# A change to a kernel

A Trainium2 kernel in raw Bass. Each change is traced through the code before it is run; then its result is given, and at the end why.

## The inputs

From the reference program:

~~~python
D_MODEL = 1024
BATCH = 1
SEQ = 256
DEPTH = 2
PLE_DIM = 256
N_HEADS = 16
HEAD_DIM = 64
ATT_DIM = N_HEADS * HEAD_DIM
NSA_KV_HEADS = 4
NSA_KV_DIM = NSA_KV_HEADS * HEAD_DIM
CMP_BLOCK = 32
CMP_STRIDE = 16
CMP_HIDDEN = 256
SEL_BLOCK = 64
SEL_TOPN = 16
WINDOW = 512
NSA_Q_BLOCK = 64
NSA_PROJ = ATT_DIM + 6 * NSA_KV_DIM + 3 * N_HEADS
MOBA_KV_HEADS = 4
MOBA_KV_DIM = MOBA_KV_HEADS * HEAD_DIM
MOBA_BLOCK = 256
MOBA_TOPK = 3
MOBA_Q_BLOCK = 16
N_GROUPS = 4
EXPERTS_PER_GROUP = 8
N_EXPERTS = N_GROUPS * EXPERTS_PER_GROUP
TOPK_IN_GROUP = 2
D_EXPERT = 128
NORM_EPS = 1e-6
FORCED_SCORE = 1e9
DEPTH_2 = 4
N_MIXERS = 3
N_SUB = 3
D_FF = 2816
MACARON_W = 0.5
N_A = (DEPTH_2 + 2) // 3
N_B = (DEPTH_2 + 1) // 3
N_C = DEPTH_2 // 3
N_A_VRES = max(N_A - 1, 0)
RW_HEAD = 64
RW_HEADS = D_MODEL // RW_HEAD
RW_DECAY_LORA = max(32, int(round(1.8 * D_MODEL ** 0.5 / 32)) * 32)
RW_AAA_LORA = max(32, int(round(1.8 * D_MODEL ** 0.5 / 32)) * 32)
RW_GN_EPS = 64e-5
MB_GROUPS = 8
def setup_inputs(seed=0):
    out = dict(first_inputs(seed))
    for name, value in second_inputs(seed + 1).items():
        if name != "x":
            out[name + "_2"] = value
    return out
def setup_inputs(seed=0):
    import zlib
    import numpy as np
    out = dict(_drawn_inputs(seed))
    spreads = {}
    factors = {'a_ck_pos': 3.877,
     'k_norm_shared': 2.956,
     'b_q_norm': 2.739,
     'moe_b_expert': 2.916,
     'rw_w1_2': 8.0,
     'rw_w2_2': 8.0,
     'rw_a0_2': 8.0,
     'rw_k_k_2': 4.356,
     'rw_k_a_2': 4.149,
     'rw_ln_w_2': 7.653,
     'rw_ln_b_2': 8.0,
     'rw_v0_2': 8.0,
     'rw_v1_2': 3.424,
     'rw_v2_2': 3.397,
     'mb_conv_b_2': 8.0,
     'mb_D_2': 5.038,
     'mb_norm_g_2': 5.744,
     'sw_q_norm_2': 8.0,
     'sw_k_norm_2': 8.0,
     'sw_sinks_2': 200.0}
    for name, (base, spread) in spreads.items():
        noise = np.random.default_rng([zlib.crc32(name.encode()), seed]).standard_normal(out[name].shape)
        drawn = base * np.exp(spread * noise) if base else spread * noise
        out[name] = jnp.asarray(drawn.astype(out[name].dtype))
    for name, factor in factors.items():
        out[name] = (out[name] * factor).astype(out[name].dtype)
    return out
~~~

## The kernel

This version passes the check below. Parts that the changes do not touch are left out, as marked.

~~~python
from contextlib import ExitStack
import itertools
import numpy as np
import concourse.bass as bass
import concourse.mybir as mybir
from concourse.alu_op_type import AluOpType as ALU
F32 = mybir.dt.float32
FR = mybir.dt.float32r
I32 = mybir.dt.int32
ACT = mybir.ActivationFunctionType
AX = mybir.AxisListType
T = 256
D = 1024
KD = 8
# ... lines 15 to 77 left out
class Layout:
# ... lines 79 to 91 left out
    def fill(self, inputs):
        small = np.zeros((128, self.cols), np.float32)
        for at, rows, cols, fn in self.params:
            a = np.asarray(fn(inputs))
            assert a.shape == (rows, cols), (a.shape, rows, cols)
            small[:rows, at:at + cols] = a
        flat = np.empty((self.size,), np.float32)
        for at, rows, cols, fn in self.chunks:
            a = np.asarray(fn(inputs))
            assert a.shape == (rows, cols), (a.shape, rows, cols)
            flat[at:at + rows * cols] = a.reshape(-1)
        return small, flat
# ... lines 104 to 147 left out
class Signal:
    def __init__(self, sem):
        self.sem, self.count, self.value, self.counted = sem, 0, {}, False
    def up(self, *events, by=1):
        self.count += by
        for event in events:
            self.value[event] = self.count
        return self.sem, by
# ... lines 156 to 158 left out
    def last(self):
        return self.sem, self.count
class Uncounted:
    def then_inc(self, sem, by):
        return self
class Engine:
    def __init__(self, real, identity):
        self.real, self.identity, self.seen = real, identity, {}
    def wait_ge(self, sem, value):
        if self.real is not None and value > self.seen.get(sem.name, 0):
            self.real.wait_ge(sem, value)
            self.seen[sem.name] = value
    def tt(self, out, a, b, op):
        return self.real.tensor_tensor(out, a, b, op) if self.real else Uncounted()
    def ts(self, out, a, s1, s2, op0, op1=None):
        if not self.real:
            return Uncounted()
        if op1 is None:
            return self.real.tensor_scalar(out, a, s1, None, op0)
        return self.real.tensor_scalar(out, a, s1, s2, op0, op1)
    def stt(self, out, a, s, b, op0, op1):
        if not self.real:
            return Uncounted()
        return self.real.scalar_tensor_tensor(out=out, in0=a, scalar=s, in1=b, op0=op0, op1=op1)
# ... lines 183 to 189 left out
    def copy(self, out, a):
        return self.real.tensor_copy(out, a) if self.real else Uncounted()
    def fill(self, out, value):
        return self.real.memset(out, value) if self.real else Uncounted()
    def recip(self, out, a):
        return self.real.reciprocal(out, a) if self.real else Uncounted()
    def red(self, out, a, op):
        return self.real.tensor_reduce(out, a, AX.X, op) if self.real else Uncounted()
    def act(self, out, a, func, bias=0.0, scale=1.0, accum=None):
        if not self.real:
            return Uncounted()
        return self.real.activation(out, a, func, bias=bias, scale=scale, accum_out=accum)
    def mm(self, out, l, r, start, stop, skip=False):
        if not self.real:
            return Uncounted()
        return self.real.matmul(out, l, r, start=start, stop=stop, skip_group_check=skip)
# ... lines 206 to 219 left out
        self.by, self.old, self.after = by, old, after
# ... lines 221 to 230 left out
        self.st, self.name, self.kt, self.groups = st, name, kt, groups
# ... lines 232 to 236 left out
def build_program(nc, stop=None):
# ... lines 238 to 242 left out
    def sb(name, cols, dt=F32, rows=128):
        return ctx.enter_context(nc.sbuf_tensor(name, [rows, cols], dt))
# ... lines 245 to 248 left out
    product, scored, turned, summed, small = (signal(n) for n in ("product", "scored", "turned", "summed", "small"))
    w_hi, x_hi, a_out, a_step = (signal(n) for n in ("w_hi", "x_hi", "a_out", "a_step"))
    w_lo_v, x_lo, v_out, x_new, v_ada, v_step = (
        signal(n) for n in ("w_lo_v", "x_lo", "v_out", "x_new", "v_ada", "v_step"))
# ... lines 253 to 255 left out
    xT = sb("xT", 2048)
    hT = sb("hT", 2048)
    sq = sb("sq", 2048)
    vfirst = sb("vfirst", 2048)
    prm = sb("prm", L.cols)
    cst = sb("cst", NC)
    ones = sb("ones", 256)
    mods = sb("mods", 288)
    cact = sb("cact", 8)
# ... lines 265 to 270 stand in the diff
    dl = sb("dl", 32)
    WK = 23 * 1024 - 64
    with nc.sbuf_tensor("wk", [128, WK], F32) as region:
# ... lines 274 to 294 left out
    ident = C("ident")
    X3, H3, Q3 = (v3(t, 0, 8, T) for t in (xT, hT, sq))
# ... lines 297 to 318 left out
        def take(self, e, key, *freed):
            i = self.ids[self.at % len(self.ids)]
            self.at += 1
            return self.hold(e, i, key, *freed)
# ... lines 323 to 327 left out
    bk = Banks()
    def bank(*key):
        return pb[where.get(key, 0)]
# ... lines 331 to 398 left out
        def take(self, n):
            early = []
            if len(self.ahead) < n:
                early = self.more(max(n, len(self.slots)) - len(self.ahead))
            out = self.ahead[:n]
            del self.ahead[:n]
            return out, early
# ... lines 406 to 448 left out
        e.mm(out, w[0], x[0], start, False, skip=True)
        e.mm(out, w[0], x[1], False, False, skip=True)
        return e.mm(out, w[1], x[0], False, stop, skip=True)
# ... lines 452 to 469 left out
    def squares_dve(e, lin, dst, at=0):
        for g in lin.groups:
            split_lo_v(e, g.due)
            for m in g.ms:
                e.wait_ge(*product[lin.st, lin.name, m])
                e.copy(dst[:, at + m, :], bank(lin.st, lin.name, m)[:, 0:T]).then_inc(*v_out.up((lin.st, lin.name, m)))
# ... lines 476 to 500 left out
    def gated_dve(e, lin, l):
        for g in lin.groups:
            split_lo_v(e, g.due if g is not lin.groups[-1] else early(lin.st + 1))
            for m in g.ms:
                e.wait_ge(*product[lin.st, lin.name, m])
                e.stt(X3[:, m, :], bank(lin.st, lin.name, m)[:, 0:T], mod(l, 1, 2, m), X3[:, m, :], ALU.mult,
                      ALU.add).then_inc(*x_new.up((lin.st, m), (lin.st, lin.name, m)))
    def newton(e, out, a, b, c, *events):
        e.wait_ge(*v_step.last)
        e.ts(out.bitcast(I32), a.bitcast(I32), -0.5, RSQRT_MAGIC, ALU.mult, ALU.add).then_inc(*v_step.up())
        e.ts(b, a, -0.5, None, ALU.mult).then_inc(*v_step.up())
        for n in range(3):
            e.wait_ge(*v_step.last)
            e.tt(c, out, out, ALU.mult).then_inc(*v_step.up())
            e.wait_ge(*v_step.last)
            e.tt(c, c, b, ALU.mult).then_inc(*v_step.up())
            e.wait_ge(*v_step.last)
            e.stt(out, c, 1.5, out, ALU.add, ALU.mult).then_inc(*v_step.up(*(events if n == 2 else ())))
    def norm_act(e, st):
# ... lines 520 to 558 stand in the diff
                    e.wait_ge(*x_lo[st, "kv", k])
                e.stt(H3[:, k, :], X3[:, k, :], gain(k), rsb[:, :], ALU.mult, ALU.mult).then_inc(
                    *v_step.up((st, tag, "h", k)))
# ... lines 562 to 565 left out
    def scaled_act(e, st, tag, hi):
        for k in range(KD):
# ... lines 568 to 571 left out
    def adaln_gains_dve(e, st, l, s):
        e.wait_ge(*v_ada["mods", 24 * (l + 1) - 1])
        e.ts(gs[:, 0:8], mods[:, l * 72 + s * 24 + 8:l * 72 + s * 24 + 16], 1.0, None, ALU.add).then_inc(*v_step.up())
# ... lines 575 to 581 stand in the diff
                e.stt(H3[:, k, :], X3[:, k, :], gs[:, k:k + 1], rsb[:, :], ALU.mult, ALU.mult).then_inc(
                    *v_step.up((st, "h", k)))
            if halves and k > 0:
                e.wait_ge(*x_hi[st, "h", k - 1])
                e.stt(Hl[:, k - 1, :], H3[:, k - 1, :], mod(l, s, 0, k - 1), Hh[:, k - 1, :], ALU.add,
                      ALU.subtract).then_inc(*x_lo.up((st, "h", k - 1)))
    def adaln_act(e, st, l, s, dst):
        e.wait_ge(*v_ada["mods", 24 * (l + 1) - 1])
        for k in range(KD):
            e.wait_ge(*v_step[st, "h", k])
            e.act(dst[:, k, :], H3[:, k, :], ACT.Identity, bias=mod(l, s, 0, k)).then_inc(*x_hi.up((st, "h", k)))
# ... lines 593 to 601 left out
    def ada_act(e, i, st):
# ... lines 603 to 605 left out
        if i:
            e.wait_ge(*summed["ada", i - 1])
        e.wait_ge(*landed(ada[i][2]))
        for n in range(2):
            e.act(ada_acc[:, n * 384:(n + 1) * 384], w[:, n, :], ACT.Copy, scale=cact[:, n:n + 1]).then_inc(
                *a_step.up(("ada", i, n)))
    def ada_dve(e, i):
        w = ada[i][2].dst.rearrange("p (k n) -> p k n", k=8)
        acc = [ada_acc[:, n * 384:(n + 1) * 384] for n in range(2)]
        for k in range(2, 8):
# ... lines 616 to 619 left out
            e.stt(acc[k % 2], w[:, k, :], cact[:, k:k + 1], acc[k % 2], ALU.mult, ALU.add).then_inc(
# ... lines 621 to 623 left out
    def ada_pe(e, i):
        ps = bk.take(e, ("ada", i), (v_ada, ("mods", i)))
# ... lines 626 to 628 left out
        ins.then_inc(*summed.up(("ada", i)))
    def ada_mods_dve(e, i):
        l, c, _ = ada[i]
        e.wait_ge(*summed["ada", i])
# ... lines 633 to 639 left out
        s.st = st
# ... lines 641 to 645 left out
        g.st, g.units, g.first, g.pieces, g.ada, g.summed = st, units, first, [], {}, {}
# ... lines 647 to 673 left out
    def glu_pe(e, g, ready, hooks=(), cw=None):
        st = g.st
# ... lines 676 to 698 left out
        def spread(u):
# ... lines 700 to 702 left out
            e.mm(ps[:, 0:T], row_spread(u, 32), cw, True, True).then_inc(*summed.up(key))
# ... lines 704 to 730 left out
        st = g.st
# ... lines 732 to 761 left out
        st = g.st
# ... lines 763 to 806 left out
        ps = bk.take(e, (key, "sum"), (v_step, (key, "sum")))
# ... lines 808 to 812 left out
    def head_var_dve(e, key, base, n, mult, add, op1=ALU.add):
        e.wait_ge(*summed[key, "sum"])
        e.wait_ge(*v_step.last)
        ps = bank(key, "sum")[base:base + 16, 0:n]
# ... lines 817 to 821 left out
        ps = bk.take(e, (key, "spread", k), freed)
# ... lines 823 to 829 left out
        def __init__(self, h, q, k, bias, v, sink=None, gate=None, first=True, last=True, extra=(), q_key=None, k_key=None,
                     ready=()):
# ... lines 832 to 901 left out
    def attention_dve(e, st, units, off, bias_ready=None):
# ... lines 903 to 949 left out
    def nsa(st):
# ... lines 951 to 972 left out
        bias = [wk[:, 4192 + h * 384:4192 + (h + 1) * 384] for h in range(16)]
# ... lines 974 to 1007 left out
        def pe(e):
# ... lines 1009 to 1039 left out
            head_spread_pe(e, (st, "kc"), 0, hr[0:16, 0:60], 0, 60, (st, "kc root"), (v_out, ((st, "kc"), "unit", 0)))
            head_sums_pe(e, (st, "q"), 0, Q3, T, 8, lambda k: (a_step, (st, "q", k)))
# ... lines 1042 to 1044 left out
            for k in range(8):
                head_spread_pe(e, (st, "q"), k, hr[0:16, :], 0, T, (st, "qk root"), (v_out, ((st, "q"), "unit", k)))
            for k in range(4):
                head_spread_pe(e, (st, "k"), k, hr[32:48, :], 32, T, (st, "qk root"), (v_out, ((st, "k"), "unit", k)))
# ... lines 1049 to 1064 left out
                        ins = e.tp(ps[0:15, j * 128:(j + 1) * 128], c3[:, h4 * 4 + j, :])
                    ins.then_inc(*turned.up((st, "pc", qb, h4)))
            attention_pe(e, st, units, a_off)
# ... lines 1068 to 1074 stand in the diff
                pos = pc(f"{name}_pos", 0, 16)
                for grp in l_win[name].groups:
                    split_lo_v(e, grp.due)
# ... lines 1078 to 1089 left out
            e.copy(kcT[:, 0, :], bank(st, "kc", 0)[:, 0:60]).then_inc(*v_out.up((st, "kc", 0)))
            head_var_dve(e, (st, "kc"), 0, 60, 1 / 64, 1e-6)
            newton(e, hr[0:16, 0:60], nv[0:16, 0:60], nm[0:16, 0:60], nt[0:16, 0:60], (st, "kc root"))
            e.wait_ge(*product[st, "vc"])
            e.copy(vc, bank(st, "vc")[0:15, 0:256]).then_inc(*v_out.up((st, "vc")))
# ... lines 1095 to 1098 left out
            newton(e, hr[0:48, :], nv[0:48, :], nm[0:48, :], nt[0:48, :], (st, "qk root"))
# ... lines 1100 to 1104 left out
            for qb in range(2):
# ... lines 1106 to 1113 left out
                e.wait_ge(*v_step.last)
                e.ts(mx, mx, -1e20, None, ALU.max).then_inc(*v_step.up())
                e.wait_ge(*v_step.last)
# ... lines 1117 to 1120 left out
                e.wait_ge(*v_step.last)
                e.ts(sm, sm, 1e-30, None, ALU.max).then_inc(*v_step.up())
                e.wait_ge(*v_step.last)
                e.recip(sm, sm).then_inc(*v_step.up())
                e.wait_ge(*v_step.last)
                e.wait_ge(*a_out[st, "gate", qb])
                e.tt(sm, sm, gts[:, qb, :].rearrange("p (h b) -> p b h", b=3)[:, 0, :], ALU.mult).then_inc(*v_step.up())
                e.wait_ge(*v_step.last)
                e.tt(c3, c3, sm.unsqueeze(2).to_broadcast([128, 16, 15]), ALU.mult).then_inc(*v_step.up((st, "cmp", qb)))
                for h4 in range(4):
                    e.wait_ge(*turned[st, "pc", qb, h4])
                    e.copy(pct[:, h4 * 4:h4 * 4 + 4, qb * 128:(qb + 1) * 128],
                           bank(st, "pc", qb, h4)[0:15, 0:512].rearrange("p (h t) -> p h t", t=128)).then_inc(
                        *v_out.up((st, "pc", qb, h4)))
            attention_dve(e, st, units, a_off, (st, "bias"))
            split_lo_v(e, w_out.first)
            residual_dve(e, l_out)
# ... lines 1138 to 1143 stand in the diff
            for n in range(2):
                squares_act(e, l_k[n], kT[:, 2 * n:2 * n + 2], ksq[:, 2 * n:2 * n + 2])
            for name in ("ck", "cv"):
                for m in range(2):
                    e.wait_ge(*product[st, name + "1", m])
                    e.act(hid[name][:, m, :], bank(st, name + "1", m)[:, 0:60], ACT.Gelu_apprx_tanh).then_inc(
                        *a_out.up((st, name + "1", m)))
            e.wait_ge(*v_out[st, "kc", 0])
            e.act(csq[:, 0, :], kcT[:, 0, :], ACT.Square).then_inc(*a_step.up((st, "kc", 0)))
            squares_act(e, l_q, qT, Q3)
            tokens_act(e, "gate", gts, 48, ACT.Sigmoid)
            tokens_act(e, "vS", vS, 256, ACT.Copy)
            for qb in range(2):
                if qb == 0:
                    tokens_act(e, "vW", vW, 256, ACT.Copy)
                e.wait_ge(*v_step[st, "cdiff", qb])
                e.act(cs, cs, ACT.Exp).then_inc(*a_step.up((st, "cexp", qb)))
            attention_act(e, st, units, a_off)
            split_hi(e, w_out.first)
            last_hi(e, l_out)
        def pool(e):
            split_lo_g(e, w.first)
            alibi_pool(e, st, bias)
# ... lines 1167 to 1171 left out
    def grouped(st, slots_in, w_kv, w_q, x_kv, t_kv, x_q, t_q, a_off, w_o, slots_out, early, gains, bias, sinks, bias_ready):
# ... lines 1173 to 1222 left out
        def act(e):
            squares_act(e, l_k, kT, ksq)
            squares_act(e, l_q, qT, Q3)
            for tb in range(2):
                e.wait_ge(*product[st, "v", tb])
                if tb == 0:
                    e.wait_ge(*summed[(st, "k"), "sum"])
                e.act(vv[:, tb, :], bank(st, "v", tb)[:, 0:256], ACT.Copy).then_inc(*a_out.up((st, "v", tb)))
            split_hi(e, w_out.first)
            attention_act(e, st, units, a_off)
            last_hi(e, l_out)
# ... lines 1234 to 1241 left out
    def moba(st):
        S = stage(st)
        offs = [3072, 3456] + [8192 + h * 384 for h in range(14)]
        bias = [wk[:, o:o + 384] for o in offs]
        A = grouped(st, (6, 7), lambda I: np.asarray(I["w_kv_shared"]), lambda I: np.asarray(I["b_w_q"])[0], in_hx, "kv",
                    in_hz, "q", 8192 + 14 * 384, lambda I: np.asarray(I["b_w_out"])[0], (7, 6, 5, 4, 3, 2), 1,
                    ("b_q", "k_shared"), lambda h: bias[h], None, (st, "bias"))
        def pe(e):
# ... lines 1250 to 1256 stand in the diff
            A.dve(e)
# ... lines 1258 to 1263 stand in the diff
        def pool(e):
            alibi_pool(e, st, bias)
            A.pool(e)
        S.pe, S.dve, S.act, S.pool = pe, dve, act, pool
    def swa(st, l):
# ... lines 1269 to 1272 left out
                    lambda h: pc("sinks", h), None)
        def pe(e):
            norm_pe(e, st)
# ... lines 1276 to 1288 stand in the diff
            A.pool(e)
        S.pe, S.dve, S.act, S.pool = pe, dve, act, pool
    def moe(st, l, slot0, after):
# ... lines 1292 to 1299 left out
        def take(n):
            nonlocal o
            o += n
            a = sq[:, o - n:o]
            return a.rearrange("p (b n) -> p b n", b=2)
# ... lines 1305 to 1318 left out
        def pe(e):
            def norm_and_logits():
# ... lines 1321 to 1324 left out
                ins.then_inc(*summed.up((st, "var")))
# ... lines 1326 to 1328 left out
                ins.then_inc(*summed.up((st, "lg")))
# ... lines 1330 to 1342 left out
        def first_max(e, src, n, mx, eq, cum, oh, event):
            e.red(flat(mx), src, ALU.max).then_inc(*v_step.up())
            e.wait_ge(*v_step.last)
            e.tt(eq, src, across(mx, n), ALU.is_equal).then_inc(*v_step.up())
            e.wait_ge(*v_step.last)
# ... lines 1348 to 1350 left out
            e.wait_ge(*v_step.last)
            e.stt(oh, cum, 1.0, eq, ALU.is_equal, ALU.mult).then_inc(*v_step.up((st, event)))
            e.wait_ge(*v_step[st, event])
        def choose(e):
# ... lines 1355 to 1360 left out
            e.wait_ge(*v_step.last)
            e.recip(gw, gw).then_inc(*v_step.up())
# ... lines 1363 to 1367 left out
            e.wait_ge(*v_step.last)
            e.red(el_, p4, ALU.add).then_inc(*v_step.up())
            e.wait_ge(*v_step.last)
            first_max(e, el_, 8, m1, eq1, cum1, oh1, "first")
            e.stt(el2, oh1, -3e38, el_, ALU.mult, ALU.add).then_inc(*v_step.up())
            e.wait_ge(*v_step.last)
# ... lines 1374 to 1376 left out
            e.ts(den, e2, 1.0, None, ALU.add).then_inc(*v_step.up())
            e.wait_ge(*v_step.last)
            e.recip(den, den).then_inc(*v_step.up())
            e.wait_ge(*v_step.last)
            e.tt(den, den, gw, ALU.mult).then_inc(*v_step.up())
            c4 = cw.rearrange("p b (g e) -> p b g e", g=4)
            for b in range(2):
                e.stt(wgt[:, b, :], oh2[:, b, :], e2[:, b], oh1[:, b, :], ALU.mult, ALU.add).then_inc(*v_step.up())
                e.wait_ge(*v_step.last)
                e.ts(wgt[:, b, :], wgt[:, b, :], den[:, b], None, ALU.mult).then_inc(*v_step.up())
                e.wait_ge(*v_step.last)
# ... lines 1388 to 1390 left out
        def dve(e):
            for k in range(KD):
                e.ts(H3[:, k, :], X3[:, k, :], gain(k), None, ALU.mult).then_inc(*v_step.up((st, "h", k)))
# ... lines 1394 to 1396 left out
            def norm_and_logits():
                split_lo_v(e, G_.pieces[1])
                e.wait_ge(*summed[st, "var"])
                e.wait_ge(*v_step.last)
                e.ts(nv[:, :], bank(st, "var")[:, 0:T], 1.0 / D, 1e-6, ALU.mult, ALU.add).then_inc(*v_step.up((st, "var")))
                newton(e, rsb[:, :], nv[:, :], nm[:, :], nt[:, :], (st, "rs"))
                e.wait_ge(*v_step[st, "rs"])
                e.wait_ge(*summed[st, "lg"])
                e.tt(lgT, bank(st, "lg")[0:36, 0:T], rsb[0:36, :], ALU.mult).then_inc(*v_out.up((st, "lg")))
                e.wait_ge(*v_out[st, "lg"])
                e.ts(lgT, lgT, pc(f"moe_b{l}", 0, 1, 36), None, ALU.add).then_inc(*v_step.up((st, "lgT")))
            def logits_by_token():
                e.wait_ge(*turned[st, "lgt"])
                e.copy(lg, bank(st, "lgt")[:, 0:72].rearrange("p (b n) -> p b n", b=2)).then_inc(*v_out.up((st, "lgt")))
                split_lo_v(e, G_.pieces[2])
                choose(e)
            def weights_by_expert():
                e.wait_ge(*turned[st, "cwt"])
                e.tt(cwT, bank(st, "cwt")[0:32, 0:T], rsb[0:32, :], ALU.mult).then_inc(*v_out.up((st, "cwT")))
# ... lines 1416 to 1418 left out
        def act(e):
            for k in range(KD):
                e.wait_ge(*x_new[st - 1, 7])
                e.act(Hh[:, k, :], X3[:, k, :], ACT.Copy, scale=gain(k)).then_inc(*x_hi.up((st, "h", k)))
            def norm_and_logits():
                split_hi(e, G_.pieces[1])
            def logits_by_token():
                split_hi(e, G_.pieces[2])
                for name, a in (("ge", ge), ("e2", e2)):
                    e.wait_ge(*v_step[st, name])
                    e.act(a, a, ACT.Exp).then_inc(*a_step.up((st, name)))
            glu_act(e, G_, (norm_and_logits, logits_by_token, lambda: None), True)
        def pool(e):
            for k in range(KD):
                e.wait_ge(*x_new[st - 1, k])
                e.tt(Q3[:, k, :], X3[:, k, :], X3[:, k, :], ALU.mult).then_inc(*g_step.up((st, "square", k)))
            glu_pool(e, G_)
        S.pe, S.dve, S.act, S.pool = pe, dve, act, pool
    def ffn(st, l, s, w, slot0, after=None):
# ... lines 1438 to 1444 left out
        def pe(e):
            norm_pe(e, st)
# ... lines 1447 to 1453 stand in the diff
                *v_step.up((st, "half")))
            def finish(m, ps):
                e.wait_ge(*v_step[st, "half"])
                e.stt(X3[:, m, :], ps, gs[:, 8 + m:9 + m], X3[:, m, :], ALU.mult, ALU.add).then_inc(*x_new.up((st, m)))
# ... lines 1458 to 1463 stand in the diff
            glu_pool(e, G_)
        S.pe, S.dve, S.act, S.pool = pe, dve, act, pool
    def ple(st, l):
# ... lines 1467 to 1469 left out
        w = Weights(st, range(8), None, (D, D, lambda I, n0, n1: np.asarray(I["ple_w_gate"])[l][:, n0:n1]),
                    (D, 256, lambda I, n0, n1: np.asarray(I["ple_w_proj"])[l][:, n0:n1]), ahead=4)
        S.first = w.first
        l_gate, l_proj = w.lin("gate"), w.lin("proj")
        def pe(e):
            norm_pe(e, st)
            lin_pe(e, l_gate, in_hx, lambda c: (x_lo, (st, "h", c)), a_out)
# ... lines 1477 to 1483 stand in the diff
            for g in l_proj.groups:
                split_lo_v(e, g.due if g is not l_proj.groups[-1] else early(st + 1))
                for m in g.ms:
                    e.wait_ge(*product[st, "proj", m])
                    e.wait_ge(*a_out[st, "gate", m])
                    e.tt(Q3[:, m, :], Q3[:, m, :], bank(st, "proj", m)[:, 0:T], ALU.mult).then_inc(
                        *v_out.up((st, "proj", m)))
                    e.wait_ge(*v_out[st, "proj", m])
# ... lines 1492 to 1497 stand in the diff
                split_hi(e, g.due)
                for m in g.ms:
                    e.wait_ge(*product[st, "gate", m])
                    e.act(Q3[:, m, :], bank(st, "gate", m)[:, 0:T], ACT.Sigmoid).then_inc(*a_out.up((st, "gate", m)))
            last_hi(e, l_proj)
# ... lines 1503 to 1508 left out
    def mamba(st, l):
# ... lines 1510 to 1512 left out
        w = Weights(st, [4, 5, 6, 7] * 8 + [4, 5] * 8, None,
                    (4096, D, lambda I, n0, n1: W(2048 + n0, 2048 + n1)(I)), (2048, D, lambda I, n0, n1: W(n0, n1)(I)),
# ... lines 1515 to 1517 left out
        w_out = Weights(st, (4, 5, 6, 7), (x_new, (st - 1, 7)),
                        (D, 2048, lambda I, n0, n1: np.asarray(I["mb_w_out_2"])[0][:, n0:n1]), ahead=2,
                        later=(summed, (st, "squares")))
# ... lines 1521 to 1536 left out
        def softplus_act(e):
# ... lines 1538 to 1540 left out
            e.wait_ge(*a_step.last)
            e.act(ee, ee, ACT.Exp, scale=-1.0).then_inc(*a_step.up((st, "dt exp")))
# ... lines 1543 to 1546 left out
        def softplus_dve(e):
# ... lines 1548 to 1550 left out
            e.ts(r, ee, 2.0, None, ALU.add).then_inc(*v_step.up((st, "sp", 0)))
            yield
            e.wait_ge(*v_step[st, "sp", 0])
            e.recip(r, r).then_inc(*v_step.up((st, "sp", 1)))
# ... lines 1555 to 1562 left out
            e.ts(p, s2, 1.0 / 19, None, ALU.mult).then_inc(*v_step.up((st, "sp", 4)))
            yield
            for i, n in enumerate((17, 15, 13, 11, 9, 7, 5, 3)):
                e.wait_ge(*v_step[st, "sp", 4 + i])
                e.stt(p, p, 1.0 / n, s2, ALU.add, ALU.mult).then_inc(*v_step.up((st, "sp", 5 + i)))
                yield
            e.wait_ge(*v_step[st, "sp", 12])
            e.stt(p, p, 1.0, ee, ALU.add, ALU.mult).then_inc(*v_step.up((st, "sp", 13)))
            yield
            e.wait_ge(*v_step[st, "sp", 13])
            e.ts(p, p, 2.0, None, ALU.mult).then_inc(*v_step.up((st, "sp", 14)))
            yield
            e.wait_ge(*v_step[st, "sp", 14])
            e.stt(v, v, 0.0, p, ALU.max, ALU.add).then_inc(*v_step.up((st, "sp", 15)))
# ... lines 1577 to 1580 left out
            e.ts(ee, v, eA, -1.0, ALU.mult, ALU.mult).then_inc(*v_step.up((st, "sp", 16)))
            yield
            e.wait_ge(*v_step[st, "sp", 16])
            e.scan(r, ones[0:32, 0:T], ee).then_inc(*v_step.up((st, "acum")))
            yield
        def pe(e):
# ... lines 1587 to 1608 left out
            for h in range(34):
                if h < 32:
# ... lines 1611 to 1618 left out
                    e.mm(ps[:, 0:T], row_spread(h, 32), acum, True, True).then_inc(*summed.up((st, "seg", h)))
# ... lines 1620 to 1631 left out
                for m in ([(h - 5) // 2] if h >= 5 and h % 2 else []) + ([15] if h == 33 else []):
                    if m == 0:
                        bk.hold(e, 7, (st, "squares"), (v_step, (st, "squares")))
                    e.wait_ge(*a_step[st, "y2", m])
                    ins = e.mm(pb[7][0:8, 0:T], selg[:, m // 2 * 8:(m // 2 + 1) * 8], zT[:, m, :], m == 0, m == 15)
                    if m == 15:
                        ins.then_inc(*summed.up((st, "squares")))
            bk.use(range(8))
            for g in range(8):
                ps = bk.take(e, (st, "root", g), (v_out, (st, "root", g)))
                e.wait_ge(*v_step[st, "group root"])
                e.mm(ps[:, 0:T], row_spread(g, 8), hr[0:8, :], True, True).then_inc(*summed.up((st, "root", g)))
            lin_pe(e, l_out, lambda m: (yh(m), yl(m)), low_ready, x_new)
        def dve(e):
# ... lines 1646 to 1652 stand in the diff
            e.ts(v, bank(st, "dt")[0:32, 0:T], pc("dt_bias", 0, 1, 32), None, ALU.add).then_inc(*v_out.up((st, "dt")))
            for j in range(3):
                e.fill(xp[j][:, 0:3], 0.0).then_inc(*v_step.up((st, "pad")))
            steps = softplus_dve(e)
            for g in l_conv.groups:
                split_lo_v(e, g.due)
                for c in g.ms:
                    next(steps, None)
                    e.wait_ge(*a_step[st, "tap", c])
                    for k in (1, 2, 3):
                        e.stt(acc[c % 3], xp[c % 3][:, k:k + T], pc(f"conv{k}", c), acc[c % 3], ALU.mult, ALU.add).then_inc(
                            *v_step.up((st, "conv", c)))
                        if k < 3:
                            e.wait_ge(*v_step.last)
            for n, t in enumerate((dtT, acT)):
                e.wait_ge(*turned[st, "dtT", n])
                e.copy(t, bank(st, "dtT", n)[:, 0:64].rearrange("p (b n) -> p b n", b=2)).then_inc(
# ... lines 1670 to 1681 left out
            for h in range(34):
                if h < 32:
# ... lines 1684 to 1689 left out
                    e.wait_ge(*summed[st, "seg", h])
# ... lines 1691 to 1694 left out
                    e.ts(b[:, 256:384], ps[:, 128:256], acT[:, 1, h:h + 1], 0.0, ALU.subtract, ALU.min).then_inc(
# ... lines 1696 to 1701 left out
                if h >= 2 and h % 2:
                    m = (h - 2) // 2
                    e.wait_ge(*product[st, "head", h - 2])
                    e.stt(xsT[:, m, :], xsT[:, m, :], pc("mb_D", m), pb[m % 2][:, 0:T], ALU.mult, ALU.add).then_inc(
                        *v_out.up((st, "y", m)))
            e.wait_ge(*summed[st, "squares"])
            e.wait_ge(*v_step.last)
            e.ts(nv[0:8, :], pb[7][0:8, 0:T], 1.0 / 256, 1e-6, ALU.mult, ALU.add).then_inc(*v_step.up((st, "squares")))
            newton(e, hr[0:8, :], nv[0:8, :], nm[0:8, :], nt[0:8, :], (st, "group root"))
# ... lines 1711 to 1714 left out
            for g in range(8):
                e.wait_ge(*summed[st, "root", g])
                for m in (2 * g, 2 * g + 1):
                    e.wait_ge(*a_step[st, "y2", m])
                    e.stt(xsT[:, m, :], xsT[:, m, :], pc("mb_g", m), bank(st, "root", g)[:, 0:T], ALU.mult,
                          ALU.mult).then_inc(*v_out.up((st, "yn", m), *([(st, "root", g)] if m % 2 else [])))
                    if m:
                        low(m - 1)
            gated_dve(e, l_out, l)
        def act(e):
            e.wait_ge(*x_new[st - 1, 7])
# ... lines 1726 to 1731 stand in the diff
                e.wait_ge(*v_step[st, "conv", c])
                e.act(dst(c), acc[c % 3], ACT.Silu).then_inc(*a_step.up((st, "silu", c)))
            for g in l_conv.groups:
                split_hi(e, g.due)
                for c in g.ms:
                    e.wait_ge(*product[st, "conv", c])
                    e.wait_ge(*v_step[st, "conv", c - 3] if c >= 3 else v_step[st, "pad"])
                    e.act(xp[c % 3][:, 3:259], bank(st, "conv", c)[:, 0:T], ACT.Copy).then_inc(*a_out.up((st, "conv", c)))
                    e.wait_ge(*a_out[st, "conv", c])
                    e.act(acc[c % 3], xp[c % 3][:, 0:T], ACT.Identity, scale=pc("conv0", c),
                          bias=pc("conv_b", c)).then_inc(*a_step.up((st, "tap", c)))
                    if c:
                        silu(c - 1)
                    next(steps, None)
            silu(31)
            for g in l_z.groups:
                split_hi(e, g.due)
                for m in g.ms:
                    e.wait_ge(*product[st, "z", m])
                    e.act(zT[:, m, :], bank(st, "z", m)[:, 0:T], ACT.Silu).then_inc(*a_out.up((st, "z", m)))
            split_hi(e, w_out.first)
            for h in range(34):
                if h < 32:
                    e.wait_ge(*v_out[st, "seg", h])
                    e.act(Gb[h % 4], Gb[h % 4], ACT.Exp).then_inc(*a_step.up((st, "decay", h)))
                if h >= 2 and h % 2:
                    m = (h - 2) // 2
                    e.wait_ge(*g_step[st, "y", m])
                    e.act(zT[:, m, :], xsT[:, m, :], ACT.Square).then_inc(*a_step.up((st, "y2", m)))
            e.wait_ge(*summed[st, "squares"])
            for m in range(16):
                e.wait_ge(*v_out[st, "yn", m])
                e.act(yh(m), xsT[:, m, :], ACT.Copy).then_inc(*x_hi.up((st, "o", m)))
            last_hi(e, l_out)
# ... lines 1766 to 1778 left out
    def rwkv(st, l, j):
# ... lines 1780 to 1845 left out
        def pe(e):
# ... lines 1847 to 1881 left out
            def sum_bonus(k):
# ... lines 1883 to 1886 left out
                if k == 7:
                    ins.then_inc(*summed.up((st, "bonus")))
# ... lines 1889 to 1900 left out
            for k in range(8):
                head_spread_pe(e, (st, "y"), k, hr[0:16, :], 0, T, (st, "y root"), (v_out, (st, "yn", k)))
            lin_pe(e, l_out, in_hx, lambda c: (x_lo, (st, "o", c)), x_new)
        def mixed(e, m, k, dst):
            e.wait_ge(*v_step[st, "dx0", k])
            e.wait_ge(*g_step[st, "dx", k])
            return e.stt(dst[:, k, :], dx3[:, k, :], pc(f"mu{j}{m}", k), H3[:, k, :], ALU.mult, ALU.add)
        def split_mix_dve(e, m, lo_):
            for k in range(9):
                if k < 8:
                    mixed(e, m, k, Q3).then_inc(*v_step.up((st, "mix", m, k)))
                if k:
                    e.wait_ge(*x_hi[st, "mix", m, k - 1])
                    e.tt(lo_[:, k - 1, :], Q3[:, k - 1, :], (Ah if m == 2 else Hh)[:, k - 1, :], ALU.subtract).then_inc(
                        *x_lo.up((st, "mix", m, k - 1)))
                yield
        def split_mix_act(e, m, hi):
            for k in range(9):
                if k < 8:
                    e.wait_ge(*v_step[st, "mix", m, k])
                    if m == 3:
                        e.wait_ge(*product[st, "r", 7])
                    e.act(hi[:, k, :], Q3[:, k, :], ACT.Copy).then_inc(*x_hi.up((st, "mix", m, k)))
# ... lines 1924 to 1930 stand in the diff
                e.wait_ge(*x_hi[st, "h", k])
                e.ts(dx3[:, k, 0:1], H3[:, k, 0:1], -1.0, None, ALU.mult).then_inc(*v_step.up((st, "dx0", k)))
            for _ in split_mix_dve(e, 0, Hl):
# ... lines 1934 to 1940 left out
            for g in l_v.groups:
                split_lo_v(e, g.due)
                for m in g.ms:
                    e.wait_ge(*product[st, "v", m])
                    e.wait_ge(*a_out[st, "k", m])
                    e.ts(kk3[:, m, :], k3[:, m, :], pc(f"k_k{j}", m), None, ALU.mult).then_inc(*v_step.up((st, "kk", m)))
# ... lines 1947 to 1951 left out
            newton(e, kn, nv[0:16, :], nm[0:16, :], nt[0:16, :], (st, "kn root"))
# ... lines 1953 to 1955 left out
            if j:
                for m in range(8):
                    e.wait_ge(*a_out[st, "v", m])
                    e.tt(diff3[:, m, :], vfirst[:, m * T:(m + 1) * T], v3_[:, m, :], ALU.subtract).then_inc(*v_step.up())
                    e.wait_ge(*v_step.last)
                    e.wait_ge(*a_out[st, "v2", m])
                    e.tt(diff3[:, m, :], diff3[:, m, :], sig3[:, m, :], ALU.mult).then_inc(*v_step.up((st, "diff", m)))
            for k in range(8):
                e1, e2, e3 = (ex3[k % 2][:, n, :] for n in range(3))
                e.wait_ge(*summed[(st, "kn"), "spread", k])
# ... lines 1966 to 1969 left out
                e.ts(Q3[:, k, :], a3[:, k, :], -1.0, pc(f"k_a{j}", k), ALU.add, ALU.mult).then_inc(*v_step.up())
                e.wait_ge(*v_step.last)
                e.stt(k3[:, k, :], Q3[:, k, :], 1.0, k3[:, k, :], ALU.add, ALU.mult).then_inc(*v_step.up((st, "kmix", k)))
# ... lines 1973 to 1975 left out
                e.stt(Q3[:, k, :], r3[:, k, :], pc(f"r_k{j}", k), k3[:, k, :], ALU.mult, ALU.mult).then_inc(
# ... lines 1977 to 1979 left out
                e.copy(dl[:, 4 * k:4 * k + 4], e2.rearrange("p (n c) -> p n c", c=64)[:, :, 63])
                e.wait_ge(*a_step[st, "e1", k])
                e.stt(kk3[:, k, :], kk3[:, k, :], -1.0, e1, ALU.mult, ALU.mult).then_inc(*v_step.up((st, "tile", k)))
            e.wait_ge(*summed[st, "bonus"])
            e.copy(hr[0:16, :], pb[1][0:16, 0:T]).then_inc(*v_out.up((st, "bonus")))
# ... lines 1985 to 1988 left out
            newton(e, hr[0:16, :], nv[0:16, :], nm[0:16, :], nt[0:16, :], (st, "y root"))
            for k in range(9):
                if k < 8:
                    e.wait_ge(*summed[(st, "y"), "spread", k])
                    e.wait_ge(*g_step[st, "yg", k])
                    e.stt(y3[:, k, :], y3[:, k, :], pc(f"ln_w{j}", k), bank((st, "y"), "spread", k)[:, 0:T], ALU.mult,
# ... lines 1995 to 1997 left out
                    e.tt(Hl[:, k - 1, :], y3[:, k - 1, :], Hh[:, k - 1, :], ALU.subtract).then_inc(
                        *x_lo.up((st, "o", k - 1)))
# ... lines 2000 to 2005 stand in the diff
            for lin, dst, mix in ((l_r, r3, split_mix_act(e, 2, Ah)), (l_k, k3, split_mix_act(e, 3, Hh))):
                for g in lin.groups:
# ... lines 2008 to 2027 left out
            for name, dst, bias in (("w2", lw3, f"w0{j}"), ("a2", a3, f"a0{j}")) + ((("v2", sig3, "v01"),) if j else ()):
                for m in range(8):
                    e.wait_ge(*product[st, name, m])
                    e.act(dst[:, m, :], bank(st, name, m)[:, 0:T], ACT.Sigmoid, bias=pc(bias, m)).then_inc(
# ... lines 2032 to 2035 left out
            for m in range(8):
# ... lines 2037 to 2043 left out
                e.act(e2, c3[:, m, :], ACT.Exp, scale=-KAPPA).then_inc(*a_step.up((st, "e2", m)))
                e.act(e3, c3[:, m, :], ACT.Exp, scale=KAPPA).then_inc(*a_step.up((st, "e3", m)))
                e.wait_ge(*g_step[st, "cut", m])
                e.act(e1, lw3[:, m, :], ACT.Exp, scale=-KAPPA).then_inc(*a_step.up((st, "e1", m)))
# ... lines 2048 to 2221 left out
        def pair_dve(e, m, n, mem):
# ... lines 2223 to 2263 left out
            for c in range(4):
# ... lines 2265 to 2275 left out
                e.copy(mem.U[rs, hf, :], bank(*key)[rs, 0:128]).then_inc(*v_out.up(key))
# ... lines 2277 to 2299 left out
            e.copy(y3[:, m, :], bank(st, m, "y")[:, 0:T]).then_inc(*v_out.up((st, m, "y")))
            yield
            e.wait_ge(*small[st, m, "mean"])
            e.stt(y3[:, m, :], bank(st, m, "mean")[:, 0:T], -1.0 / 64, y3[:, m, :], ALU.mult, ALU.add).then_inc(
# ... lines 2304 to 2306 left out
        def pair_act(e, m, n, mem):
# ... lines 2308 to 2341 left out
            e.wait_ge(*v_out[st, m, "mean"])
            e.act(kk3[:, m, :], y3[:, m, :], ACT.Square).then_inc(*a_step.up((st, "y2", m)))
            e.wait_ge(*v_out[st, m, "b"])
            e.act(v3_[:, m, :], v3_[:, m, :], ACT.Identity, bias=pc(f"ln_b{j}", m)).then_inc(*a_step.up((st, "vb", m)))
# ... lines 2346 to 2365 left out
    ffn(11, 1, 2, 1, 3, (summed, (10, "squares")))
# ... lines 2367 to 2379 left out
        for s in stages:
            s.pe(e)
    def vector_program(e):
# ... lines 2383 to 2388 stand in the diff
        for k in range(8):
            e.fill(selg[:, k * 9:k * 9 + 1], 1.0).then_inc(*v_step.up())
            e.fill(selw[0:64, k * 16 + 2 * k:k * 16 + 2 * k + 1], 1.0).then_inc(*v_step.up())
            e.fill(selw[64:128, k * 16 + 2 * k + 1:k * 16 + 2 * k + 2], 1.0).then_inc(
# ... lines 2393 to 2421 left out
    bk = Banks()
# ... lines 2423 to 2451 left out
~~~

## The check

Each version is built for the chip and then run in the instruction-level simulator with its race detector on. The run must end, and the outputs must be finite and agree with the reference within bounds. A version can fail by a data race, a semaphore race, a deadlock, NaN or inf, wrong values, a read of memory that it has not written, or a refusal by the build. The simulator fills memory that was never written with NaN and refuses most reads of bytes that still belong to an earlier tile.

## Change 1, to the kernel above

~~~diff
--- before.py
+++ after.py
@@ -265,6 +265,7 @@
     rsb = sb("rsb", 256)
     nv, nm, nt = sb("nv", 256), sb("nm", 256), sb("nt", 256)
     gs = sb("gs", 16)
+    eps = sb("eps", 2)
     ring = sb("ring", NSLOT * SLOT)
     selw, selg = sb("selw", 128), sb("selg", 64)
     hr, bsum = sb("hr", 256, rows=48), sb("bsum", 256, rows=16)
@@ -520,39 +521,31 @@
         for k in range(KD):
             e.wait_ge(*x_new[st - 1, k])
             e.act(Q3[:, k, :], X3[:, k, :], ACT.Square).then_inc(*a_step.up((st, "square", k)))
-    def norm_sums_dve(e, st):
-        for k in range(2, KD):
+    def norm_pe(e, st):
+        ps = bk.take(e, (st, "mean"), (a_out, (st, "minus half")))
+        for k in range(KD):
             e.wait_ge(*a_step[st, "square", k])
-            if k >= 4:
-                e.wait_ge(*v_step[st, "squares", k - 2])
-            e.tt(Q3[:, k % 2, :], Q3[:, k % 2, :], Q3[:, k, :], ALU.add).then_inc(*v_step.up((st, "squares", k)))
-    def norm_pe(e, st):
-        p0, p1 = (bk.take(e, (st, "mean", n), (v_step, (st, "mean"))) for n in range(2))
-        for k in range(2):
-            e.wait_ge(*v_step[st, "squares", 6 + k])
-            e.mm(p0[:, 0:1], Q3[:, k, 0:128], ones[:, 0:1], k == 0, k == 1)
-            ins = e.mm(p1[:, 0:1], Q3[:, k, 128:256], ones[:, 0:1], k == 0, k == 1)
+            ins = e.mm(ps[:, 0:T], ones[:, 0:128], Q3[:, k, :], k == 0, k == KD - 1)
         ins.then_inc(*summed.up((st, "mean")))
-        ps = bk.take(e, (st, "scale"), (v_out, (st, "scale")))
-        e.wait_ge(*v_step[st, "diag"])
-        for n in range(2):
-            ins = e.mm(ps[:, n * 128:(n + 1) * 128], ones[:, 0:128], rsb[:, n * 128:(n + 1) * 128], True, True)
-        ins.then_inc(*summed.up((st, "scale")))
+    def norm_root_act(e, st):
+        e.wait_ge(*v_step["eps"])
+        e.wait_ge(*summed[st, "mean"])
+        e.act(nv[:, :], bank(st, "mean")[:, 0:T], ACT.Sqrt, bias=eps[:, 0:1], scale=1.0 / D).then_inc(
+            *a_out.up((st, "root")))
+        e.act(nm[:, :], bank(st, "mean")[:, 0:T], ACT.Identity, bias=eps[:, 1:2], scale=-0.5 / D).then_inc(
+            *a_out.up((st, "minus half")))
     def norm_dve(e, st):
-        e.wait_ge(*summed[st, "mean"])
-        for n in range(2):
-            e.wait_ge(*v_step.last)
-            e.ts(nv[:, n:n + 1], bank(st, "mean", n)[:, 0:1], 1.0 / D, 1e-6, ALU.mult, ALU.add).then_inc(
-                *v_step.up(*([(st, "mean")] if n else [])))
-        newton(e, nt[:, 2:4], nv[:, 0:2], nm[:, 0:2], nt[:, 0:2], (st, "root"))
-        e.wait_ge(*v_step[st, "root"])
-        for n in range(2):
-            e.ts(rsb[:, n * 128:(n + 1) * 128], ident, nt[:, 2 + n:3 + n], None, ALU.mult).then_inc(
-                *v_step.up(*([(st, "diag")] if n else [])))
-        e.wait_ge(*summed[st, "scale"])
-        e.copy(rsb[:, :], bank(st, "scale")[:, 0:T]).then_inc(*v_out.up((st, "scale")))
+        e.wait_ge(*a_out[st, "root"])
+        e.recip(nt[:, :], nv[:, :]).then_inc(*v_step.up())
+        e.wait_ge(*v_step.last)
+        e.tt(nv[:, :], nt[:, :], nt[:, :], ALU.mult).then_inc(*v_step.up())
+        e.wait_ge(*v_step.last)
+        e.wait_ge(*a_out[st, "minus half"])
+        e.tt(nv[:, :], nv[:, :], nm[:, :], ALU.mult).then_inc(*v_step.up())
+        e.wait_ge(*v_step.last)
+        e.stt(rsb[:, :], nv[:, :], 1.5, nt[:, :], ALU.add, ALU.mult).then_inc(*v_step.up((st, "scale")))
     def scaled_dve(e, st, tag, lo, gain):
-        e.wait_ge(*v_out[st, "scale"])
+        e.wait_ge(*v_step[st, "scale"])
         for k in range(KD + 1):
             if k < KD:
                 if tag == "q":
@@ -575,7 +568,7 @@
         e.wait_ge(*v_step.last)
         e.tt(gs[:, 0:8], gs[:, 0:8], pc(f"ng{l}{s}", 0, 8), ALU.mult).then_inc(*v_step.up((st, "gains")))
     def adaln_dve(e, st, l, s, halves):
-        e.wait_ge(*v_out[st, "scale"])
+        e.wait_ge(*v_step[st, "scale"])
         e.wait_ge(*v_step[st, "gains"])
         for k in range(KD + 1 if halves else KD):
             if k < KD:
@@ -1068,7 +1061,6 @@
             lin_pe(e, l_out, in_hx, lambda c: (x_lo, (st, "o", c)), x_new)
         def dve(e):
             split_lo_v(e, w.first)
-            norm_sums_dve(e, st)
             norm_dve(e, st)
             scaled_dve(e, st, "h", Hl, lambda k: pc("ln_mix0", k))
             for name in ("ck", "cv"):
@@ -1138,6 +1130,7 @@
         def act(e):
             split_hi(e, w.first)
             norm_act(e, st)
+            norm_root_act(e, st)
             scaled_act(e, st, "h", Hh)
             for name in ("ck", "cv"):
                 due_hi(e, l_win[name])
@@ -1250,7 +1243,6 @@
             norm_pe(e, st)
             A.pe(e)
         def dve(e):
-            norm_sums_dve(e, st)
             norm_dve(e, st)
             scaled_dve(e, st, "kv", Hl, lambda k: pc("kv_norm", k))
             scaled_dve(e, st, "q", Zl, lambda k: pc("ln_mix1", k))
@@ -1258,6 +1250,7 @@
             residual_dve(e, A.l_out)
         def act(e):
             norm_act(e, st)
+            norm_root_act(e, st)
             scaled_act(e, st, "kv", Hh)
             scaled_act(e, st, "q", Zh)
             A.act(e)
@@ -1276,13 +1269,13 @@
             A.pe(e)
         def dve(e):
             adaln_gains_dve(e, st, l, 1)
-            norm_sums_dve(e, st)
             norm_dve(e, st)
             adaln_dve(e, st, l, 1, True)
             A.dve(e)
             gated_dve(e, A.l_out, l)
         def act(e):
             norm_act(e, st)
+            norm_root_act(e, st)
             adaln_act(e, st, l, 1, Hh)
             A.act(e)
         def pool(e):
@@ -1447,7 +1440,6 @@
             glu_pe(e, G_, lambda k: [(x_lo, (st, "h", k))])
         def dve(e):
             adaln_gains_dve(e, st, l, s)
-            norm_sums_dve(e, st)
             norm_dve(e, st)
             adaln_dve(e, st, l, s, True)
             e.ts(gs[:, 8:16], mods[:, l * 72 + s * 24 + 16:l * 72 + s * 24 + 24], 0.5, None, ALU.mult).then_inc(
@@ -1458,6 +1450,7 @@
             glu_dve(e, G_, finish)
         def act(e):
             norm_act(e, st)
+            norm_root_act(e, st)
             adaln_act(e, st, l, s, Hh)
             glu_act(e, G_)
         def pool(e):
@@ -1477,7 +1470,6 @@
             lin_pe(e, l_proj, lambda k: (ph[:, k * T:(k + 1) * T], pl[:, k * T:(k + 1) * T]),
                    lambda c: (g_step, (st, "p")), v_out)
         def dve(e):
-            norm_sums_dve(e, st)
             norm_dve(e, st)
             scaled_dve(e, st, "h", Hl, lambda k: pc(f"ln_ple{l}", k))
             due_lo_v(e, l_gate)
@@ -1492,6 +1484,7 @@
                     e.tt(X3[:, m, :], X3[:, m, :], Q3[:, m, :], ALU.add).then_inc(*x_new.up((st, m)))
         def act(e):
             norm_act(e, st)
+            norm_root_act(e, st)
             scaled_act(e, st, "h", Hh)
             e.act(ph, pT, ACT.Copy).then_inc(*x_hi.up((st, "p")))
             for g in l_gate.groups:
@@ -1646,7 +1639,6 @@
             e.wait_ge(*x_hi[st, "dt weights"])
             e.tt(w_dt[1], c_dt.dst, w_dt[0], ALU.subtract).then_inc(*v_step.up((st, "dt weights")))
             adaln_gains_dve(e, st, l, 1)
-            norm_sums_dve(e, st)
             norm_dve(e, st)
             adaln_dve(e, st, l, 1, True)
             e.wait_ge(*product[st, "dt"])
@@ -1726,6 +1718,7 @@
             e.wait_ge(*landed(c_dt))
             e.act(w_dt[0], c_dt.dst, ACT.Copy).then_inc(*x_hi.up((st, "dt weights")))
             norm_act(e, st)
+            norm_root_act(e, st)
             adaln_act(e, st, l, 1, Hh)
             steps = softplus_act(e)
             def silu(c):
@@ -1924,7 +1917,6 @@
                 yield
         def dve(e):
             adaln_gains_dve(e, st, l, 1)
-            norm_sums_dve(e, st)
             norm_dve(e, st)
             adaln_dve(e, st, l, 1, False)
             for k in range(8):
@@ -2000,6 +1992,7 @@
             gated_dve(e, l_out, l)
         def act(e):
             norm_act(e, st)
+            norm_root_act(e, st)
             adaln_act(e, st, l, 1, H3)
             for _ in split_mix_act(e, 0, Hh):
                 pass
@@ -2383,6 +2376,8 @@
         e.wait_ge(s_in, 48)
         e.fill(ones[:, :], 1.0).then_inc(*v_step.up())
         e.fill(nv[:, :], 1.0).then_inc(*v_step.up())
+        e.fill(eps[:, 0:1], 1e-6).then_inc(*v_step.up())
+        e.fill(eps[:, 1:2], -0.5e-6).then_inc(*v_step.up("eps"))
         e.fill(selg[:, :], 0.0).then_inc(*v_step.up())
         e.fill(selw[:, :], 0.0).then_inc(*v_step.up())
         e.wait_ge(*v_step.last)
~~~

### Trace

1. Hunks in order.
   - `eps = sb("eps", 2)`: 8 new bytes per partition.
   - `norm_sums_dve` is removed. `norm_pe` takes one bank `(st, "mean")` instead of three and sums eight Q3 chunks against `ones[:, 0:128]` into `[128, 256]`.
   - New `norm_root_act`: ScalarE reads that bank and writes all of nv and nm, raising a_out twice.
   - `norm_dve` is rewritten: nt, nv and rsb are written over 256 columns, with v_step `(st, "scale")` at the end.
   - `scaled_dve` and `adaln_dve` wait on v_step instead of v_out for "scale".
   - nsa, moba, swa, ffn, ple, mamba and rwkv drop the DVE sums and gain the ACT call.
   - vector_program fills the two eps columns and raises "eps".

2. Arithmetic of the new norm. With v = mean + 1e-6, ACT writes nv = sqrt(v) from `scale=1.0 / D` and bias 1e-6, then nm = -0.5·mean - 0.5e-6 = -0.5v. DVE computes nt = 1/nv = y, nv = y², nv = y²·(-0.5v), and rsb = (nv + 1.5)·nt. That is one Newton step for v^(-1/2). The ones matmul puts the sum on all 128 partitions, so rsb has the broadcast form that the old diag matmul gave. The values hold for rsb.

3. PSUM. The output is 256 fp32 columns, 1024 bytes, inside one 2 KiB bank. The start flag is at k = 0 and the stop at k = 7. Do both ACT reads finish before the bank is reused? The freed event is `(a_out, (st, "minus half"))`, the second increment on a strict FIFO engine, and its count includes "root". This closes. Two banks fewer per norm shift the rotation of `take`; `hold` carries the freed event whichever id comes up, and its body is left out.

4. Operands. ACT reads PSUM and writes SBUF fp32, with a `[128, 1]` SBUF bias and an immediate scale, all legal. The recip, the tts and the stt on DVE have SBUF inputs starting at partition 0, in the same quadrant. The matmul has a 128-column stationary operand and 256 moving columns.

5. Order inside norm_dve. recip waits a_out "root"; the tt that writes nv waits v_step.last, so recip's read of nv is over; the product with nm waits "minus half"; the stt waits v_step.last. Every same-engine read-after-write has its semaphore, which the Trainium skill's VectorE page says the pipeline drain alone does not make safe. No gap is found here.

6. ACT writing nv and nm against earlier DVE users. ACT waits `summed[st, "mean"]`, which follows the squares, which follow `x_new[st - 1, k]`. Earlier newton calls feed results that lead to that x_new, and their reads of nv and nm are followed by v_step.last waits. At the first stage the fill of nv precedes the "eps" increment, and `e.wait_ge(*v_step["eps"])` needs that count. Ordered.

7. Q3. Eight chunks are now read by PE. Later writers such as squares_act into Q3 in nsa and mixed in rwkv run after ACT's wait on summed "mean" or after "scale". Ordered.

8. Removed waits. PE formerly waited on v_step "squares", which also covered the fill of ones. Now PE waits only on a_step. Is the fill ordered before PE's first read of ones? The lines that open the PE program and raise the last selw fill are left out, so this is undecided. It is not used as a finding.

9. Deadlock. In each act program norm_root_act sits between norm_act and scaled_act or adaln_act. The latter already waited on v_step "h", which already needed norm_pe. The added wait needs nothing later, so no cycle appears.

10. Space. 8 bytes are added; prm, cst and ring have sizes left out, so a total cannot be formed.

11. What does nv hold after norm_dve, and who reads it next? Before the change, norm_dve wrote only `nv[:, n:n + 1]` for n = 0, 1; columns 2 to 255 kept the 1.0 of `e.fill(nv[:, :], 1.0)`, and columns 0 and 1 held a positive variance. After the change, nv ends as y²·(-0.5v), about -0.5 in all 128 rows and 256 columns.

12. In nsa, after that, `newton(e, hr[0:48, :], nv[0:48, :], nm[0:48, :], nt[0:48, :], (st, "qk root"))` reads 48 rows. head_var_dve reads `bank(key, "sum")[base:base + 16, 0:n]`, 16 rows at a time, and the later spreads use `hr[0:16, :]` for q and `hr[32:48, :]` with base 32 for k. Does anything refill rows 16 to 31? The kc call has base 0 with 16 rows and 60 columns, q has base 0, k has base 32. No printed line writes rows 16 to 31 between norm_dve and this newton, and the fill to 1.0 of the whole nv is the line that used to make them valid.

13. Run newton on such a row. a = -0.5 has bits 0xBF000000, as int32 -1090519040. `e.ts(out.bitcast(I32), a.bitcast(I32), -0.5, RSQRT_MAGIC, ...)` gives +545259520 plus the magic number. The constant's line is left out; with the usual 0x5F3759DF = 1597463007 the sum is 2142722527. An fp32 pattern above 0x7F800000 = 2139095040 is NaN, and the sum exceeds it by 3627487, so rounding of the integer in fp32, or of nv by an ulp, does not alter it. Any magic above 0x5F000000 gives the same. With 1.0 the guess was positive and near 1.

14. Then `c = out·out`, `c·b` and the final stt keep NaN through three trips, so rows 16 to 31 of hr and nt become NaN over 256 columns. The spreads read hr rows 0 to 15 and 32 to 47 only, so the q and k roots stay right and the outputs need not be touched. The NaN is produced on the way, and the check counts that.

15. This is certain on every schedule, since nv is overwritten in the same DVE stream before the 48-row newton. The ordering question of step 8 is only possible. The new norm itself is correct and ordered; the reuse of nv as scratch removes the harmless 1.0 from the gap rows. Forecast: the run stops on non-finite values in the first nsa q/k root. The residual doubt is whether a NaN in rows that nothing consumes is flagged, and whether a left-out line refills them.

Verdict before the run: it produces NaN or inf (chance of passing: 22 in 100).

### Result

The version produced NaN or inf.

~~~text
NonfiniteError: hr has 4096 nan elements, 33.33333333333333%
~~~

## Trying a fix

Steps 11 to 14 found this: hr has 48 × 256 = 12288 elements, and its gap rows 16 to 31 are the 4096 NaN, 33.33 percent. The repair can leave nv positive after norm_dve; forming the product in nm does so without another buffer or fill.

~~~diff
--- before.py
+++ after.py
@@ -539,10 +539,10 @@
         e.recip(nt[:, :], nv[:, :]).then_inc(*v_step.up())
         e.wait_ge(*v_step.last)
-        e.tt(nv[:, :], nt[:, :], nt[:, :], ALU.mult).then_inc(*v_step.up())
+        e.wait_ge(*a_out[st, "minus half"])
+        e.tt(nm[:, :], nm[:, :], nt[:, :], ALU.mult).then_inc(*v_step.up())
         e.wait_ge(*v_step.last)
-        e.wait_ge(*a_out[st, "minus half"])
-        e.tt(nv[:, :], nv[:, :], nm[:, :], ALU.mult).then_inc(*v_step.up())
+        e.tt(nm[:, :], nm[:, :], nt[:, :], ALU.mult).then_inc(*v_step.up())
         e.wait_ge(*v_step.last)
-        e.stt(rsb[:, :], nv[:, :], 1.5, nt[:, :], ALU.add, ALU.mult).then_inc(*v_step.up((st, "scale")))
+        e.stt(rsb[:, :], nm[:, :], 1.5, nt[:, :], ALU.add, ALU.mult).then_inc(*v_step.up((st, "scale")))
     def scaled_dve(e, st, tag, lo, gain):
         e.wait_ge(*v_step[st, "scale"])
~~~

Every row of nv keeps the positive sqrt(v), so the 48-row newton stays finite in the gap rows. The two products still give -0.5v·y², now in nm, after the wait on "minus half"; increment counts and space are unchanged. Later newton calls rewrite nm before reading it. The remaining risk is an ordering fault in a later stage that the early stop hid, such as a left-out user of sq, or a changed bank rotation. Chance of passing: 77 in 100.

The patched version passed the check.

The run confirms that the reuse of `nv` as scratch was the fault, with both products now in `nm`; it did not run on a chip. For the check this cures the fault, keeping the new norm whole. The first product now waits on "minus half", which `nt * nt` did not. No other printed place needs mending. The named risk, a left-out user of sq, was a guess and did not show.

## Why change 1 failed

The deciding rule is arithmetic from the code: the shift-and-subtract guess in `newton` needs a positive input in every row it reads, used or not. Before the change, `norm_dve` wrote only columns 0 and 1 of `nv`, with positive variances, and `e.fill(nv[:, :], 1.0)` protected the rest of the gap rows. By the printed reads, no output uses those rows, so a chip's results would probably be unharmed (not run).

On a chip. Only the checker objects to this; by the code and the pages no harm to the result on a chip follows (not run).

The trace in hindsight. Steps 11 to 14 decided it. Recounted, -1090519040, 545259520, 2142722527 and the excess 3627487 all hold.

One side remark in step 13 is too wide: "Any magic above 0x5F000000 gives the same". The Vector engine adds in fp32, so a magic barely above 0x5F000000 can round to the pattern of infinity instead of NaN. The usual constant is far from that limit.

Step 13 guessed the magic, and steps 3, 8, 10 and 12 touched left-out lines. The result settles the doubt that step 15 left open: NaN in rows that no printed spread reads is flagged. The patched version keeps the same `norm_pe` and passed, so the ordering question of step 8 met no objection in the simulator.

To carry over. When a change reuses a shared buffer as scratch, check what it leaves in rows that a later, wider instruction reads without refilling, and whether the sign and range suit that instruction, here a bit-trick root over 48 rows of which 32 matter.
